# A change to a kernel

A Trainium2 kernel in Tile. Each change is traced through the code before it is run; then its result is given, and at the end why.

## The inputs

From the reference program:

~~~python
D_MODEL = 1024
BATCH = 1
SEQ = 256
DEPTH = 2
N_MIXERS = 2
N_GLA_LAYERS = (DEPTH + 1) // 2
N_SB_LAYERS = DEPTH // 2
D_FF = 2816
EPS = 1e-6
GLA_HEADS = 4
GLA_DK = D_MODEL // 2
GLA_DV = D_MODEL
GLA_HK = GLA_DK // GLA_HEADS
GLA_HV = GLA_DV // GLA_HEADS
GLA_GATE_RANK = 16
GLA_GATE_TAU = 16.0
GLA_CHUNK = 64
GLA_IN_COLS = GLA_DK + GLA_DK + GLA_DV + GLA_DV + GLA_GATE_RANK
SB_HEADS = 16
SB_HD = D_MODEL // SB_HEADS
SB_QBLOCK = 128
SB_IN_COLS = 3 * D_MODEL
DEPTH_2 = 1
D_MIX = D_MODEL
D_CONV = D_MIX // 2
D_ATTN = D_MIX - D_CONV
CONV_WIDTH = 3
CONV_GROUPS = 8
HEAD_DIM = 64
V_DIM = 2 * HEAD_DIM
N_HEADS = D_ATTN // V_DIM
Q_WIDTH = N_HEADS * 2 * HEAD_DIM
D_IN = 3 * D_CONV + 2 * Q_WIDTH + N_HEADS * V_DIM
Q_BLOCK = 128
N_EXPERT_GROUPS = 4
EXPERTS_PER_GROUP = 8
TOP_K = 2
D_EXPERT = D_MODEL // 2
_drawn_inputs = setup_inputs
def setup_inputs(seed=0):
    out = dict(first_inputs(seed))
    for name, value in second_inputs(seed + 1).items():
        if name != "x":
            out[name + "_2"] = value
    return out
def setup_inputs(seed=0):
    import zlib
    import numpy as np
    out = dict(_drawn_inputs(seed))
    spreads = {}
    factors = {'conv_out_g_2': 12.511,
     'q_norm_g_2': 4.094,
     'k_norm_g_2': 4.936,
     'lambda_k2_2': 3.907,
     'attn_subln_g_2': 13.408,
     'lambda_q1_2': 2.948,
     'ffn_norm_g_2': 5.352}
    for name, (base, spread) in spreads.items():
        noise = np.random.default_rng([zlib.crc32(name.encode()), seed]).standard_normal(out[name].shape)
        drawn = base * np.exp(spread * noise) if base else spread * noise
        out[name] = __import__('jax').numpy.asarray(drawn.astype(out[name].dtype))
    for name, factor in factors.items():
        out[name] = (out[name] * factor).astype(out[name].dtype)
    return out
~~~

## The kernel

This version passes the check below. Parts that the changes do not touch are left out, as marked.

~~~python
import math
from contextlib import ExitStack
import numpy as np
import concourse.bass as bass
import concourse.tile as tile
from concourse import mybir
F32 = mybir.dt.float32
F32R = mybir.dt.float32r
BF16 = mybir.dt.bfloat16
I32 = mybir.dt.int32
U8 = mybir.dt.uint8
AF = mybir.ActivationFunctionType
OP = mybir.AluOpType
AX = mybir.AxisListType
P = 128
T = 256
D = 1024
ND = D // P
DFF = 2816
NF = DFF // P
EPS = 1e-6
TW = 2048
NE = 32
SL = 64
# ... lines 25 to 32 stand in the diff
C0 = 4
EXPERT = ["w_exp_gate_2", "w_exp_up_2", "w_exp_down_2"]
def weight_plan():
    plan = []
    def ffn(which, l):
        for j in range(NF // 2 + 1):
            if j < NF // 2:
                plan.append(("gu", which, l, 2 * j))
                plan.append(("gu", which, l, 2 * j + 1))
            if j > 0:
                plan.append(("dn", which, l, j - 1))
    def cols(name, l, lo, hi):
        for c in range(lo, hi, 256):
            plan.append(("col", name, l, c))
    ffn("ffn1", 0)
    cols("gla_w_in", 0, 0, 3072)
    cols("gla_w_out", 0, 0, 1024)
    ffn("ffn2", 0)
    ffn("ffn1", 1)
    for g in range(4):
        for s in range(3):
            cols("sb_w_in", 0, s * 1024 + g * 256, s * 1024 + g * 256 + 256)
    cols("sb_w_out", 0, 0, 1024)
    ffn("ffn2", 1)
    for s in (3, 4):
        cols("w_in_2", 0, s * 512, s * 512 + 512)
    for g in range(2):
        for s in (0, 2, 1):
            cols("w_in_2", 0, s * 512 + g * 256, s * 512 + g * 256 + 256)
    cols("w_in_2", 0, 2560, 3072)
    cols("w_out_2", 0, 0, 1024)
    for e in range(NE + 1):
        if e < NE:
            plan.append(("ex", "w_exp_gate_2", e, 0))
            plan.append(("ex", "w_exp_gate_2", e, 1))
        for name, i in (("w_exp_down_2", e - 1), ("w_exp_up_2", e)):
            if 0 <= i < NE:
                plan.append(("ex", name, i, 0))
                plan.append(("ex", name, i, 1))
    return plan
def weight_places(plan):
    n = len(plan) - 6 * NE
    return [n + 6 * k[2] + EXPERT.index(k[1]) * 2 + k[3] if k[0] == "ex" else i for i, k in enumerate(plan)]
def pack_weights(inp, plan):
    out = np.empty((len(plan), P, TW), np.float32)
    for n, (kind, name, l, j) in zip(weight_places(plan), plan):
        if kind == "gu":
            o = out[n].reshape(P, ND, 2, P)
            for s, part in enumerate(("_w_gate", "_w_up")):
                w = inp[name + part][l][:, j * P:(j + 1) * P]
                o[:, :, s, :] = w.reshape(ND, P, P).transpose(1, 0, 2)
        elif kind == "dn":
            w = inp[name + "_w_down"][l][j * 256:(j + 1) * 256]
            out[n].reshape(P, 2, D)[:] = w.reshape(2, P, D).transpose(1, 0, 2)
        elif kind == "col":
            w = inp[name][l][:, j:j + 256]
            out[n].reshape(P, ND, 256)[:] = w.reshape(ND, P, 256).transpose(1, 0, 2)
        else:
            w = inp[name][0][l // 8, l % 8]
            k = w.shape[0] // 2
            w = w[j * k:(j + 1) * k]
            out[n].reshape(P, k // P, w.shape[1])[:] = w.reshape(k // P, P, w.shape[1]).transpose(1, 0, 2)
    return out
def chan(v):
    return v.reshape(-1, P).T
SMALL = [("ffn1_norm", 16), ("mix_norm", 16), ("ffn2_norm", 16), ("final_norm", 8), ("attn_norm_g_2", 8),
         ("ffn_norm_g_2", 8), ("gla_o_norm", 2), ("conv_w_2", 12), ("conv_out_g_2", 4), ("q_norm_g_2", 1),
         ("k_norm_g_2", 1), ("attn_subln_g_2", 1), ("lam", 256), ("lr", ND * 16), ("gk", 512), ("wr", ND * 36)]
def small_offsets():
    off, o = {}, 0
    for n, w in SMALL:
        off[n] = (o, w)
        o += w
    return off, o
def pack_small(inp):
    off, width = small_offsets()
    out = np.zeros((P, width), np.float32)
    def put(name, a):
        o, w = off[name]
        out[:a.shape[0], o:o + w] = a
# ... lines 113 to 126 left out
CONST = [("ident", P), ("ntri", P), ("before", P), ("negs", P), ("negc", P), ("half", 2), ("stack", SL),
         ("iota64", SL), ("slot", 1), ("down32", NE)]
# ... lines 129 to 134 left out
def make_const():
# ... lines 136 to 153 left out
    put("down32", np.broadcast_to(64.0 - np.arange(NE)[None, :], (P, NE)))
    return out
def make_masks():
    p, f = np.arange(P)[:, None], np.arange(P)[None, :]
    ms = [p == f]
    for m in (64, 32, 16, 8, 4, 2, 1):
        t = f[:, f[0] % (2 * m) >= m]
        ms.append((p // (2 * m) == t // (2 * m)) & (p % (2 * m) < m))
    return np.concatenate(ms, axis=1).astype(np.float32)
# ... lines 163 to 165 left out
class Feed:
# ... lines 167 to 198 left out
    def load_pieces(self, between):
        r = self.pool.tile([P, TW], F32, name="raw", tag="raw", bufs=self.rb)
        src, n = self.wts[self.places[self.nl]], len(between)
        w = TW // n
        for i, load in enumerate(between):
            if load is not None:
                load()
            self.nc.sync.dma_start(out=r[:, i * w:(i + 1) * w], in_=src[:, i * w:(i + 1) * w])
# ... lines 207 to 255 left out
def body(ctx, tc, xin, small, cst, masks, groups, wts, out):
# ... lines 257 to 261 left out
    base = ctx.enter_context(tc.tile_pool(name="base", bufs=1))
    psum = ctx.enter_context(tc.tile_pool(name="psum", bufs=4, space=PS))
    ctx.enter_context(tc.manual_schedule())
    mm = nc.tensor.matmul
    xT = base.tile([P, ND, T], F32, name="xT")
    sm = base.tile([P, swid], F32, name="sm")
    ct = base.tile([P, cwid], F32, name="ct")
    g0 = base.tile([P, ND], F32, name="g0")
    feed = Feed(nc, base, wts, plan, 4, 4)
# ... lines 271 to 283 left out
    ones = base.tile([P, 2], F32, name="ones")
    nc.gpsimd.memset(ones, 1.0)
    one = ones[:, 0:1]
    ident = C("ident")
    hhi = base.tile([P, ND, T], F32R, name="hhi")
    hlo = base.tile([P, ND, T], F32R, name="hlo")
    ssq = base.tile([P, 2, 512], F32, name="ssq")
    rt = base.tile([P, 2], F32, name="rt")
    rb = base.tile([P, T], F32, name="rb")
# ... lines 293 to 295 left out
    def banks(name):
        return half2["pool"].tile([P, 2, 512], F32, name=name, tag="two", bufs=2)
# ... lines 298 to 305 left out
    def rsqrt_steps(pool, src, n, scale, name, dst=None):
        v = src
        if scale is not None:
            v = pool.tile([P, n], F32, name=name + "v", tag=f"nv{n}", bufs=2)
            nc.vector.tensor_scalar(v, src, scale, EPS, op0=OP.mult, op1=OP.add)
            yield
        y = pool.tile([P, n], F32, name=name + "y", tag=f"ny{n}", bufs=2)
        t = pool.tile([P, n], F32, name=name + "t", tag=f"nt{n}", bufs=2)
        nc.vector.tensor_scalar(t.bitcast(I32), v.bitcast(I32), 1, None, op0=OP.arith_shift_right)
        yield
        nc.vector.tensor_scalar(y.bitcast(I32), t.bitcast(I32), -1.0, float(0x5F3759DF), op0=OP.mult, op1=OP.add)
        yield
        for k in range(3):
            nc.vector.scalar_tensor_tensor(t, y, -0.5, y, op0=OP.mult, op1=OP.mult)
            yield
            nc.vector.tensor_mul(t, t, v)
            yield
            o = y if dst is None or k < 2 else dst
            nc.vector.scalar_tensor_tensor(o, t, 1.5, y, op0=OP.add, op1=OP.mult)
            if k < 2:
                yield
        return o
    def rsqrt(pool, src, n, scale, name, dst=None):
        steps = rsqrt_steps(pool, src, n, scale, name, dst)
# ... lines 330 to 339 left out
    def squares(j, engine=nc.gpsimd):
        src = xT[:, 2 * j:2 * j + 2, :].rearrange("p c t -> p (c t)")
        if j == 0:
            nc.scalar.activation(ssq[:, 0, :], src, AF.Square)
        else:
            nc.scalar.activation(ssq[:, 1, :], src, AF.Square)
            (engine if j < 3 else nc.vector).tensor_add(ssq[:, 0, :], ssq[:, 0, :], ssq[:, 1, :])
        if j == 3:
            fold(ssq[:, 0, :])
    def fold(s):
        nc.vector.tensor_add(s[:, :T], s[:, :T], s[:, T:])
    held = {}
    def stats_sums(ms=None):
        if ms is None:
            ms = bank("ms")
        held["ms"] = ms
        for tb in range(2):
            mm(ms[:, tb:tb + 1], lhsT=ssq[:, 0, tb * P:tb * P + P], rhs=one, start=True, stop=True)
        rsqrt(base, ms[:, 0:2], 2, 1.0 / D, "rs", rt)
    def spread(dst, col):
        for tb in range(2):
            mm(dst[:, tb * P:(tb + 1) * P], lhsT=col(tb).to_broadcast([P, P]), rhs=ident, start=True, stop=True)
    def stats_spread():
        b = held["ms"][:, T:]
        spread(b, lambda tb: rt[:, tb:tb + 1])
        nc.vector.tensor_copy(rb, b)
    def finish(j, acc, g, engine=nc.gpsimd):
        x2 = xT[:, 2 * j:2 * j + 2, :].rearrange("p c t -> p (c t)")
        nc.vector.tensor_add(x2, x2, acc)
# ... lines 369 to 373 left out
    def mm3(o, whi, wlo, xhi, xlo, start, stop):
        mm(o, lhsT=whi, rhs=xhi, start=start, stop=False, skip_group_check=True)
        mm(o, lhsT=whi, rhs=xlo, start=False, stop=False, skip_group_check=True)
        mm(o, lhsT=wlo, rhs=xhi, start=False, stop=stop, skip_group_check=True)
# ... lines 378 to 381 left out
    def ffn(which, l, gnext, at=0):
        with tc.tile_pool(name="ffn", bufs=2) as pool, tc.tile_pool(name="ffna", bufs=1, space=PS) as pacc:
            acc = four(pacc, "acc")
            act = {}
            tables(SILU)
            def gu(f):
# ... lines 388 to 396 left out
                if f == at:
                    stats_sums(acc[3])
# ... lines 399 to 414 left out
            def down(tiles, j):
                for f, hi, lo in tiles:
                    for c in (2 * j, 2 * j + 1):
                        mm3(acc[j][:, (c % 2) * T:(c % 2 + 1) * T], hi[:, c * P:(c + 1) * P], lo[:, c * P:(c + 1) * P],
                            *act[f], f == 0 and c % 2 == 0, f == NF - 1 and c % 2 == 1)
            def dtile(j):
                hi, lo = feed.take(("dn", which, l, j))
                return [(2 * j + s, hi[:, s * D:(s + 1) * D], lo[:, s * D:(s + 1) * D]) for s in range(2)]
# ... lines 423 to 440 left out
            for q in range(4):
                down(last[3:] if q < 2 else last, q)
                finish(q, acc[q], gnext)
    def out_proj(name, rows, gnext, early=None, mid=None, ahead=True):
        mid = iter(mid or ())
        done = []
        def part(q, hi, lo, acc, cs, first, last):
            for c in cs:
                for s in range(2):
                    o = c * 256 + s * P
                    mm3(acc[:, s * T:(s + 1) * T], hi[:, o:o + P], lo[:, o:o + P], *rows(c),
                        first and c == cs[0] and s == 0, last and c == cs[-1] and s == 1)
        late = [c for c in range(ND) if c not in (early or ())]
        held = []
        for q in range(4):
            t = feed.take(("col", name, 0, q * 256))
            acc = bank("acco")
            if early and q < 3:
                part(q, *t, acc, early, True, False)
                held.append((q, t, acc))
# ... lines 461 to 471 left out
                for hq, ht, hacc in held:
# ... lines 473 to 481 left out
            else:
                part(q, *t, acc, (early or []) + late, True, True)
                if q < 3:
                    feed.ahead()
                    finish(q, acc, gnext)
                else:
                    finish(q, acc, gnext, nc.vector if early else nc.gpsimd)
# ... lines 489 to 505 left out
        for tb in range(2):
# ... lines 507 to 515 left out
        for tb in range(2):
# ... lines 517 to 520 left out
    def gla(gnext):
        with tc.tile_pool(name="gla", bufs=1) as pool, tc.tile_pool(name="glaa", bufs=1, space=PS) as pacc:
# ... lines 523 to 531 left out
            vt = pool.tile([P, 2, D], F32, name="vt")
# ... lines 533 to 537 left out
            rs = gT[:, 0:4, :].rearrange("p c t -> p (c t)")
# ... lines 539 to 543 left out
            nc.gpsimd.memset(rs, 1.0)
            nc.gpsimd.memset(rs.rearrange("p (n k) -> p n k", k=K)[:, :, 0:1], 0.0)
# ... lines 546 to 569 left out
            zb = banks("zb")
# ... lines 571 to 581 left out
            nc.vector.tensor_tensor_scan(flat(bT), rs, flat(w0), 0.0, OP.mult, OP.add)
# ... lines 583 to 610 left out
            def scores(n, ka, qa):
                b = banks("sc")
# ... lines 613 to 631 left out
            def value(j):
                proj_v(("col", "gla_w_in", 0, 1024 + j * 256), lambda tb, b: nc.scalar.activation(
                    vt[:, tb, j * 256:(j + 1) * 256], b, AF.Copy, scale=rt[:, tb:tb + 1]))
# ... lines 635 to 671 left out
            for h in range(H):
                b = bank("o") if h % 2 == 0 else banks("o")[:, 0, :]
# ... lines 674 to 683 left out
            def head_sums():
                for tb in range(2):
                    for h in range(H):
                        o = (h % 2) * 512 + tb * P
                        mm(oss[:, tb * 4 + h:tb * 4 + h + 1], lhsT=flat(sq[h // 2])[:, o:o + P], rhs=one, start=True,
# ... lines 689 to 704 left out
            bcs = [bank("obc")[:, :T], bank("obc")[:, :T], banks("obc")[:, 0, :T], banks("obc")[:, 0, :T]]
# ... lines 706 to 720 left out
    def sb(gnext):
        with tc.tile_pool(name="sb", bufs=2) as pool, tc.tile_pool(name="sba", bufs=1, space=PS) as pacc:
# ... lines 723 to 729 left out
            nc.gpsimd.memset(nones, -1.0)
            ntri = C("ntri")
            rb2 = rb[:, None, :].to_broadcast([P, 2, T])
            W3 = 3 * P
            def pair(b):
                return b.rearrange("p (s t) -> p s t", s=2)
            def scores(hc, qg, kg):
                z = banks("z")
                for k in range(2):
                    ps = slice(64 * k, 64 * k + 64)
                    mm(z[:, k, :T], lhsT=kg[ps, hc, :P], rhs=qg[ps, hc, :], start=True, stop=False, skip_group_check=True)
                for k in range(2):
                    ps = slice(64 * k, 64 * k + 64)
                    mm(z[:, k, T:W3], lhsT=kg[ps, hc, P:], rhs=qg[ps, hc, P:], start=False, stop=False,
                       skip_group_check=True)
                for k in range(2):
                    mm(z[:, k, :P], lhsT=cb[:, 0, :], rhs=cb[:, 1, :], start=False, stop=False, skip_group_check=True)
                    mm(z[:, k, T:W3], lhsT=cb[:, 0, :], rhs=cb[:, 1, :], start=False, stop=False, skip_group_check=True)
                e = pool.tile([P, 2, W3], F32, name="e", bufs=2)
                nc.scalar.activation(e, z[:, :, :W3], AF.Abs)
                nc.scalar.activation(e, e, AF.Exp, scale=-1.0)
                nc.scalar.activation(e, e, AF.Ln, bias=1.0)
                nc.vector.scalar_tensor_tensor(e, z[:, :, :W3], 0.0, e, op0=OP.max, op1=OP.add)
                return z, e
            def weights(z, e):
                for k in range(2):
                    mm(z[:, k, :T], lhsT=ntri, rhs=e[:, k, :T], start=False, stop=False, skip_group_check=True)
                    mm(z[:, k, P:T], lhsT=nones, rhs=e[:, k, T:], start=False, stop=False, skip_group_check=True)
                    mm(z[:, k, T:W3], lhsT=ntri, rhs=e[:, k, T:], start=False, stop=True, skip_group_check=True)
                w = pool.tile([P, 2, W3], F32, name="w", bufs=2)
                nc.scalar.activation(w, z[:, :, :W3], AF.Exp)
                return w
            def heads_out(n, hc, w, vg):
                o = bank("o")
                for k in range(2):
                    ps = slice(64 * k, 64 * k + 64)
                    vs = slice((2 * hc + k) * 64, (2 * hc + k) * 64 + 64)
                    mm(o[ps, :T], lhsT=vg[:, 0, vs], rhs=w[:, k, :T], start=True, stop=False)
                    mm(o[ps, P:T], lhsT=vg[:, 1, vs], rhs=w[:, k, T:], start=False, stop=True)
                nc.scalar.activation(ohi[:, n, :], o[:, :T], AF.Copy)
                nc.vector.tensor_sub(olo[:, n, :], o[:, :T], ohi[:, n, :].bitcast(F32))
            def attention(g, qg, kg, vg):
                ze = [scores(hc, qg, kg) for hc in range(2)]
                yield
                ws = [weights(*x) for x in ze]
                yield
                for hc in range(2):
                    heads_out(2 * g + hc, hc, ws[hc], vg)
                yield
            steps = iter(())
            tables(EXPLN)
            for g in range(4):
                qg = pool.tile([P, 2, T], F32, name="qg")
                kg = pool.tile([P, 2, T], F32, name="kg")
                vg = pool.tile([P, 2, T], F32, name="vg")
                def q_out(b):
                    nc.vector.scalar_tensor_tensor(qg, pair(b), 0.125, rb2, op0=OP.mult, op1=OP.mult)
                bq = proj_t(("col", "sb_w_in", 0, g * 256), post=q_out if g else lambda b: stats_sums(), first=g == 0)
                next(steps, None)
                def k_out(b):
                    if not g:
                        q_out(bq)
                    nc.vector.tensor_mul(kg, pair(b), rb2)
                proj_t(("col", "sb_w_in", 0, 1024 + g * 256), post=k_out, mid=stats_spread if g == 0 else None)
                next(steps, None)
                proj_v(("col", "sb_w_in", 0, 2048 + g * 256), lambda tb, b: nc.scalar.activation(
                    vg[:, tb, :], b, AF.Copy, scale=rt[:, tb:tb + 1]))
                next(steps, None)
                steps = attention(g, qg, kg, vg)
            next(steps, None)
            out_proj("sb_w_out", lambda c: (ohi[:, c, :], olo[:, c, :]), gnext, early=list(range(6)), mid=steps)
    def final_pair(j):
        cut_pair(j, g12)
        hf = h32.rearrange("p (b c) t -> p b (c t)", b=4)
        a, b = (ssq[:, 0, :], ssq2) if j == 0 else (ssq[:, 1, :], hf[:, 1, :]) if j % 2 else (hf[:, 2, :], hf[:, 3, :])
        nc.scalar.activation(a, xT[:, 2 * j:2 * j + 2, :].rearrange("p c t -> p (c t)"), AF.Square)
        for c in (2 * j, 2 * j + 1):
            nc.scalar.activation(b[:, (c % 2) * T:(c % 2 + 1) * T], xT[:, c, :], AF.Square,
                                 scale=S("final_norm", c, c + 1))
        if j:
# ... lines 810 to 818 stand in the diff
            H4 = (P, 4, T)
            qk = [pool.tile(H4, F32, name=n) for n in ("q2", "k2")]
            sq = pool.tile(H4, F32, name="sq2")
            vt = pool.tile([P, 2, 512], F32, name="vt2")
            yT = pool.tile(H4, F32, name="yT")
            oT = pool.tile(H4, F32, name="oT")
            mhi = pool.tile([P, ND, T], F32R, name="mhi")
            mlo = pool.tile([P, ND, T], F32R, name="mlo")
            cb = pool.tile([P, 2, P], BF16, name="cb2")
            rb1, rbb = ssq[:, 1, :T], ssq[:, 1, T:]
            sel = pool.tile([2 * ND, ND * P], F32, name="sel")
            nc.sync.dma_start(out=sel, in_=groups)
            nlam = pool.tile([P, 4], F32, name="nlam")
            gq = pool.tile([P, 2], F32, name="gq")
            rt1 = pool.tile([P, 2], F32, name="rt1")
            nc.gpsimd.tensor_copy(cb[:, 0, :], ident)
            nc.gpsimd.tensor_copy(cb[:, 1, :], C("negc"))
            rb2 = rb[:, None, :].to_broadcast([P, 2, T])
            half = C("half")
            g1 = S("final_norm")
            def pair(b):
                return b.rearrange("p (s t) -> p s t", s=2)
            def stats2():
# ... lines 842 to 850 stand in the diff
                nc.vector.scalar_tensor_tensor(v[:, 2:4], ms[:, 2:4], 1.0 / D, v[:, 2:4], op0=OP.mult, op1=OP.add)
                y = rsqrt(pool, v, 4, None, "rs4")
                nc.vector.tensor_copy(rt1, y[:, 0:2])
                nc.vector.tensor_copy(rt, y[:, 2:4])
            def spread2():
                b = bank("bc")
                spread(b, lambda tb: rt[:, tb:tb + 1])
                spread(b[:, T:], lambda tb: rt1[:, tb:tb + 1])
                nc.vector.tensor_copy(rb, b[:, :T])
                nc.vector.tensor_copy(rb1, b[:, T:])
            def group_sums(ss, n, i, src):
                for tb in range(2):
                    o = (tb * n + i) * 2
                    mm(ss[:, o:o + 2], lhsT=src[:, tb * P:(tb + 1) * P], rhs=half, start=True, stop=True)
            def rows64(r, n, name):
                b = bank(name)
                for tb in range(2):
                    nc.tensor.transpose(b[:2 * n, tb * P:(tb + 1) * P], r[:, tb * 2 * n:(tb + 1) * 2 * n], ident)
                rT = pool.tile([2 * n, T], F32, name=name)
                nc.scalar.activation(rT, b[:2 * n, :T], AF.Copy)
                return rT
            def spread64(dst, rT, n, i):
                mm(dst, lhsT=sel[:2 * n, i * P:(i + 1) * P], rhs=rT, start=True, stop=True)
            def lam():
                for k in range(2):
                    nc.vector.scalar_tensor_tensor(sq[:, 0, :64], S("lam", 128 * k, 128 * k + 64), 1.0,
                                                   S("lam", 128 * k + 64, 128 * k + 128), op0=OP.mult, op1=OP.mult,
                                                   accum_out=nlam[:, k:k + 1])
                nc.scalar.activation(nlam[:, 0:2], nlam[:, 0:2], AF.Exp)
                nc.vector.tensor_sub(nlam[:, 2:3], nlam[:, 1:2], nlam[:, 0:1])
                nc.vector.tensor_scalar(nlam[:, 2:3], nlam[:, 2:3], -LAM_INIT, None, op0=OP.add)
                nc.vector.tensor_scalar(gq[:, 0:1], S("q_norm_g_2"), 0.125, None, op0=OP.mult)
                nc.vector.tensor_scalar(gq[:, 1:2], S("attn_subln_g_2"), 1.0 - LAM_INIT, None, op0=OP.mult)
            q, k = qk
            q_w, v_w, c_w = 1536, 2560, 1024
            ss = {}
            def head_scores(h0):
                parts = (slice(0, P), slice(P, 3 * P))
                out = []
                for h in (h0, h0 + 1):
                    b = banks("s2")
                    for m in range(2):
                        ps = slice(64 * m, 64 * m + 64)
                        mm(b[:, m, 0:P], lhsT=q[ps, h, 0:P], rhs=k[ps, h, 0:P], start=True, stop=False,
                           skip_group_check=True)
                    for m in range(2):
                        ps = slice(64 * m, 64 * m + 64)
                        mm(b[:, m, P:3 * P], lhsT=q[ps, h, P:], rhs=k[ps, h, :], start=False, stop=False,
                           skip_group_check=True)
                    for m in range(2):
                        for o in (0, 2 * P):
                            mm(b[:, m, o:o + P], lhsT=cb[:, 0, :], rhs=cb[:, 1, :], start=False, stop=True,
                               skip_group_check=True)
                    mx = pool.tile([P, 16], F32, name="mx", bufs=2)
                    for tb, ts in enumerate(parts):
                        nc.vector.reduce_max(mx[:, 2 * tb:2 * tb + 2], b[:, :, ts], axis=AX.X)
                    nc.vector.tensor_scalar(mx[:, 4:8], mx[:, 0:4], -1.0, None, op0=OP.mult)
                    out.append((b, mx))
                ps = []
                for b, mx in out:
                    p = pool.tile([P, 2, 3 * P], F32, name="p", bufs=4)
                    for tb, ts in enumerate(parts):
                        for m in range(2):
                            i = 2 * tb + m
                            nc.scalar.activation(p[:, m, ts], b[:, m, ts], AF.Exp, bias=mx[:, 4 + i:5 + i],
                                                 accum_out=mx[:, 8 + i:9 + i])
                    ps.append((p, mx))
                return ps
            def differences(ps):
                parts = (slice(0, P), slice(P, 3 * P))
                for p, mx in ps:
                    nc.vector.reciprocal(mx[:, 12:16], mx[:, 8:12])
                    m3 = mx[:, 12:16].rearrange("p (b m) -> p b m", m=2)
                    nc.vector.tensor_mul(m3[:, :, 1:2], m3[:, :, 1:2], nlam[:, 2:3][:, None, :].to_broadcast([P, 2, 1]))
                    for tb, ts in enumerate(parts):
                        i = 12 + 2 * tb
                        nc.scalar.activation(p[:, 1, ts], p[:, 1, ts], AF.Copy, scale=mx[:, i + 1:i + 2])
                        nc.vector.scalar_tensor_tensor(p[:, 0, ts], p[:, 0, ts], mx[:, i:i + 1], p[:, 1, ts], op0=OP.mult,
                                                       op1=OP.add)
                return [p for p, _ in ps]
# ... lines 931 to 944 left out
            def cut(c, src):
                nc.scalar.activation(mhi[:, c, :], src, AF.Copy)
                nc.vector.tensor_sub(mlo[:, c, :], src, mhi[:, c, :].bitcast(F32))
# ... lines 948 to 967 left out
            def value(j, mid=None, post=None):
                proj_v(("col", "w_in_2", 0, v_w + 256 * j), lambda tb, b: nc.scalar.activation(
                    vt[:, tb, j * 256:(j + 1) * 256], b, AF.Copy, scale=rt[:, tb:tb + 1]), mid, post)
# ... lines 971 to 1017 left out
            def out_sums(h0):
                os = bank("os")
                for h in range(2):
                    for tb in range(2):
                        i = 2 * h + tb
                        mm(os[:, i:i + 1], lhsT=sq[:, h0 + h, tb * P:(tb + 1) * P], rhs=one, start=True, stop=True)
# ... lines 1024 to 1034 left out
            residual(2)
            ss = bank("ss")
            for n, src in enumerate((sq, oT)):
                for c in range(4):
                    group_sums(ss, 8, 4 * n + c, src[:, c, :])
            r = rsqrt(pool, ss[:, :32], 32, 1.0 / 64, "rq")
            conv_c(0, u, lambda: held.update(rq=rows64(r, 8, "rqT")))
            ysq = conv_b(0)
            bq = [banks("qb") for _ in range(2)]
            for c in range(4):
                for n in range(2):
                    spread64(bq[c // 2][:, c % 2, n * T:(n + 1) * T], held["rq"], 8, 4 * n + c)
            for c in range(4):
                for n in range(2):
                    nc.vector.scalar_tensor_tensor(qk[n][:, c, :], qk[n][:, c, :],
                                                   gq[:, 0:1] if n == 0 else S("k_norm_g_2"),
                                                   bq[c // 2][:, c % 2, n * T:(n + 1) * T], op0=OP.mult, op1=OP.mult)
            u = conv_x(1)
            p = head_scores(0)
            rc0 = conv_sums(0, ysq)
            p = differences(p)
            def next_heads():
                held["rc"] = rows64(rc0, 2, "rcT")
                held["p"] = head_scores(2)
                held["aT"] = [turned(h, x) for h, x in enumerate(p)]
            conv_c(1, u, next_heads, lambda: held.update(p=differences(held["p"])))
            aT = held["aT"]
            p = held["p"]
            ysq = conv_b(1, lambda: conv_norm(0, conv_spread(held["rc"])))
            aT += [turned(2 + h, x) for h, x in enumerate(p)]
            value(0, lambda: held.update(rc=conv_sums(1, ysq)))
            head_out(0, aT[0])
            head_out(1, aT[1])
            def sums():
                held.update(rc=rows64(held["rc"], 2, "rcT"), r01=out_sums(0))
            def last_heads():
                b = conv_spread(held["rc"])
                head_out(2, aT[2])
                head_out(3, aT[3])
                conv_norm(1, b)
                for _ in feed.halves(1, nc.gpsimd):
                    pass
            value(1, sums, last_heads)
            r23 = out_sums(2)
            def tail():
                out_norm(0, held["r01"])
                yield
                out_norm(2, r23)
                yield
                residual(3)
            out_proj("w_out_2", lambda c: (mhi[:, c, :], mlo[:, c, :]), gnext, early=[0, 1, 2, 3], mid=tail(), ahead=False)
    def router_pair(j):
        if j > 1:
            logits(j - 2)
        for c in (2 * j, 2 * j + 1):
            nc.scalar.activation(h32[:, c, :], xT[:, c, :], AF.Copy, scale=S("ffn_norm_g_2", c, c + 1))
        src = xT[:, 2 * j:2 * j + 2, :].rearrange("p c t -> p (c t)")
        if j == 0:
            held["lb"] = banks("lb")
            nc.scalar.activation(ssq[:, 0, :], src, AF.Square)
        else:
            nc.scalar.activation(ssq[:, 1, :], src, AF.Square)
            if j < 3:
                nc.gpsimd.tensor_add(ssq[:, 0, :], ssq[:, 0, :], ssq[:, 1, :])
    def logits(j):
        lb = held["lb"]
        for c in (2 * j, 2 * j + 1):
            for tb in range(2):
                mm(lb[:, 0, tb * 36:tb * 36 + 36], lhsT=h32[:, c, tb * P:(tb + 1) * P], rhs=S("wr", c * 36, c * 36 + 36),
                   start=(c == 0 and tb == 0), stop=(c == ND - 1), skip_group_check=True)
    def turned_tokens():
        out = {}
        for hf in range(2):
            for tb in range(2):
                b = bank("tr")
                for c in range(4):
                    nc.tensor.transpose(b[:, c * P:(c + 1) * P], h32[:, 4 * hf + c, tb * P:(tb + 1) * P], ident)
                out[tb, hf] = b
        return out
    def route():
# ... lines 1115 to 1142 stand in the diff
            return room[:, at[0] - 2 * w:at[0]].rearrange("p (t w) -> p t w", t=2)
        def do(f, /, *a, **k):
            f(*a, **k)
            if ready:
                next(norm, None)
        lg = lb[:, :72].rearrange("p (t n) -> p t n", t=2)
        gl, el = lg[:, :, 0:4], lg[:, :, 4:36]
        m1, m2, m3, gx, gh, ge, gs = (small(4) for _ in range(7))
        ex, h1, h2, tmp = (small(NE) for _ in range(4))
        sel = S("lr", 0, NE).bitcast(BF16).rearrange("p (t w) -> p t w", t=2)
        dn = C("down32")
        def first(dst, src, top, tmp, w):
            for tb in range(2):
                V.scalar_tensor_tensor(tmp[:, tb], src[:, tb], top[:, tb], dn[:, :w], op0=OP.is_equal, op1=OP.mult)
            do(V.reduce_max, m3[:, :, 0], tmp, axis=AX.X)
            do(V.tensor_tensor, dst, tmp, m3[:, :, 0:1].to_broadcast([P, 2, w]), op=OP.is_equal)
        ready = False
        do(V.reduce_max, m1[:, :, 0], gl, axis=AX.X)
        first(gh, gl, m1[:, :, 0:1], gx, 4)
        do(V.tensor_scalar, gx, gh, 2e30, -1e30, op0=OP.mult, op1=OP.add)
        ready = True
        for tb in range(2):
            V.tensor_tensor(ex[:, tb].rearrange("p (g e) -> p g e", g=4), el[:, tb].rearrange("p (g e) -> p g e", g=4),
                            gx[:, tb][:, :, None].to_broadcast([P, 4, 8]), op=OP.min)
        do(V.reduce_max, m2[:, :, 0], ex, axis=AX.X)
        first(h1, ex, m2[:, :, 0:1], tmp, NE)
        do(V.scalar_tensor_tensor, ex, h1, -3e30, ex, op0=OP.mult, op1=OP.add)
# ... lines 1170 to 1177 stand in the diff
        for _ in norm:
            pass
        def tokens(tb, hf):
            o = slice(hf * 512, hf * 512 + 512)
            nc.scalar.activation(nhi[:, tb, o], tr[tb, hf], AF.Copy, scale=rt[:, tb:tb + 1])
            V.scalar_tensor_tensor(nlo[:, tb, o], tr[tb, hf], rt[:, tb:tb + 1], nhi[:, tb, o].bitcast(F32),
                                   op0=OP.mult, op1=OP.subtract)
        def powers():
            for tb in range(2):
                nc.scalar.activation(ge[:, tb, :], gs[:, tb, :], AF.Exp, bias=m1[:, tb, 1:2], scale=rt[:, tb:tb + 1],
                                     accum_out=m1[:, tb, 2:3])
                nc.scalar.activation(m2[:, tb, 2:3], m2[:, tb, 2:3], AF.Exp, scale=rt[:, tb:tb + 1])
        def weigh():
            V.tensor_scalar(m2[:, :, 3:4], m2[:, :, 2:3], 1.0, None, op0=OP.add)
            V.tensor_mul(m2[:, :, 3:4], m2[:, :, 3:4], m1[:, :, 2:3])
            V.reciprocal(m3[:, :, 1:2], m2[:, :, 3:4])
            V.tensor_mul(m3[:, :, 2:3], m3[:, :, 1:2], m2[:, :, 2:3])
            V.tensor_mul(h1, h1, m3[:, :, 1:2].to_broadcast([P, 2, NE]))
            V.tensor_mul(h2, h2, m3[:, :, 2:3].to_broadcast([P, 2, NE]))
            V.tensor_add(comb, h1, h2)
        def places():
            wg = bank("wg")
            for tb in range(2):
                mm(wg[:, 0:NE], lhsT=bcount[:, 1, :], rhs=sel[:, tb, :], start=(tb == 0), stop=(tb == 1))
            for tb in range(2):
                nc.tensor.transpose(wg[:NE, (1 + tb) * P:(2 + tb) * P], sv[:, tb, :], ident)
            V.tensor_copy(svT, wg[:NE, P:3 * P])
            V.tensor_scalar(h1, sv, float(CAP + 1), None, op0=OP.is_ge)
            V.tensor_mul(rest, h1, comb)
            V.reduce_max(m3[:, 0, 3:4], wg[:, 0:NE], axis=AX.X)
            V.tensor_copy(most, m3[0:1, 0, 3:4])
        V.scalar_tensor_tensor(sv, rk.rearrange("p (t e) -> p t e", t=2), 1.0, sel, op0=OP.add, op1=OP.mult)
        V.tensor_copy(gs, gl)
        carry(3)
        V.tensor_mul(m1[:, :, 1], m1[:, :, 0], rt)
        V.tensor_scalar(m1[:, :, 1], m1[:, :, 1], -1.0, None, op0=OP.mult)
        V.tensor_sub(m2[:, :, 2], m2[:, :, 1], m2[:, :, 0])
        pq0 = one_hot(0, late)
        for hf in range(2):
            for tb in range(2):
                tokens(tb, hf)
            if hf == 0:
                powers()
        return acc, pq0, weigh, places
    def one_hot(q, pool):
        pq = pool.tile([P, 2, 4, SL], F32R, name="pq", bufs=1)
        for tb in range(2):
            nc.vector.tensor_tensor(pq[:, tb], C("iota64")[:, None, :].to_broadcast([P, 4, SL]),
                                    sv[:, tb, 4 * q:4 * q + 4][:, :, None].to_broadcast([P, 4, SL]), op=OP.is_equal)
        return pq
    def moe(pool, acc, pq0, weigh, places):
        nhi = hhi.rearrange("p c t -> p (c t)").rearrange("p (b d) -> p b d", b=2)
        nlo = hlo.rearrange("p c t -> p (c t)").rearrange("p (b d) -> p b d", b=2)
        V = nc.vector
        X, CS = {}, {}
        def gather_steps(q):
            pq = one_hot(q, pool if q % 2 else late) if q else pq0
            yield
            for i in range(2):
                X[2 * q + i] = pool.tile([P, 2, ND, 2, SL], F32R, name="xg", bufs=3)
            for c in range(ND):
                b = bank("xb")
                for k, src in ((0, nhi), (1, nlo)):
                    for tb in range(2):
                        mm(b[:, k * T:(k + 1) * T], lhsT=src[:, tb, c * P:(c + 1) * P],
                           rhs=pq[:, tb].rearrange("p e s -> p (e s)"), start=(tb == 0), stop=(tb == 1))
                b4 = b.rearrange("p (k i e s) -> p i e k s", k=2, i=2, e=2)
                for i in range(2):
                    if q == 0 and c % 2 == EVP:
                        V.tensor_copy(X[i][:, :, c], b4[:, i])
                    else:
                        nc.scalar.activation(X[2 * q + i][:, :, c], b4[:, i], AF.Copy)
                if c % 2 and (c < ND - 1 or q == 0):
                    yield
            b = bank("cb")
            for e in range(4):
                for k in range(2):
                    for tb in range(2):
                        mm(b[k * SL:(k + 1) * SL, e:e + 1], lhsT=pq[:, tb, e, :].bitcast(F32),
                           rhs=comb[:, tb, 4 * q + e:4 * q + e + 1], start=(tb == 0), stop=(tb == 1))
# ... lines 1258 to 1261 left out
        W = D // 2
        feed.spare = [t.rearrange("p c t -> p (c t)") for t in (h32, xT)]
        def gate_up(name, e, then=()):
# ... lines 1265 to 1275 left out
            s = ssq[:, int(name == "w_exp_up_2"), :]
            nc.scalar.activation(s, b, AF.Copy)
            next(iter(then), None)
            if e < NE - 1 or name == "w_exp_gate_2":
# ... lines 1280 to 1295 left out
        def down(e, a):
            cs = CS[e // 4][:, e % 4:e % 4 + 1]
            b = bank("ptb")
            mm(b[:, :T], lhsT=idb[:, e:e + 1].to_broadcast([NE, P]), rhs=svT, start=True, stop=True)
# ... lines 1300 to 1302 left out
            yhi = pool.tile([P, D], F32R, name="yhi", bufs=1)
            ylo = pool.tile([P, D], F32R, name="ylo", bufs=1)
            a, s3 = a
            hi, lo = feed.take(("ex", "w_exp_down_2", e, 0))
            for k in range(2):
                for f in range(2):
                    for n, w in enumerate((hi, lo)):
                        mm(ys[k], lhsT=a[:, f].rearrange("p k s -> p (k s)"), rhs=w[:, f * D + k * W:f * D + k * W + W],
                           start=(f == 0 and n == 0), stop=False, skip_group_check=True)
            feed.ahead()
            w = feed.take(("ex", "w_exp_down_2", e, 1))
            for k in range(2):
                for f in range(2):
                    mm(ys[k][:SL], lhsT=s3[:, 2 + f, :], rhs=w[:, f * D + k * W:f * D + k * W + W], start=False,
                       stop=(f == 1), skip_group_check=True)
# ... lines 1318 to 1323 left out
        def scatter(e, pt, yhi, ylo):
            for c in range(ND):
                for n, y in enumerate((yhi, ylo)):
                    mm(acc[c // 2][:, (c % 2) * T:(c % 2 + 1) * T], lhsT=y[:, c * P:(c + 1) * P], rhs=pt,
                       start=False, stop=(e == NE - 1 and c % 2 == 1 and n == 1),
                       skip_group_check=True)
# ... lines 1330 to 1338 left out
        for e in range(NE + 1):
            if e == 4:
                reg = nc.values_load(most, min_val=0, max_val=T)
            if e < NE:
# ... lines 1343 to 1346 left out
            if e < NE:
                us = gate_up("w_exp_up_2", e, then)
            if e == NE - 1:
# ... lines 1350 to 1352 left out
            if e < NE - 1:
                a = act(e, gs, us)
                if e % 4 == 1 and 4 < e < NE - 4:
                    gat = gather_steps(e // 4 + 1)
                    next(gat)
        for j in range(4):
            x2 = xT[:, 2 * j:2 * j + 2, :].rearrange("p c t -> p (c t)")
            if j % 2:
                V.tensor_copy(x2, acc[j])
            else:
                nc.scalar.activation(x2, acc[j], AF.Copy)
            nc.sync.dma_start(out=out[:, 2 * j:2 * j + 2, :], in_=xT[:, 2 * j:2 * j + 2, :])
        return reg
    def moe_rest(reg):
        V = nc.vector
        with tc.If(reg > CAP), tc.tile_pool(name="rest", bufs=1) as pool:
            nhi = hhi.rearrange("p c t -> p (c t)")
            nlo = hlo.rearrange("p c t -> p (c t)")
            tok = pool.tile([P, D], F32, name="tok")
            hT = h32
            for tb in range(2):
                V.tensor_add(tok, nhi[:, tb * D:(tb + 1) * D].bitcast(F32), nlo[:, tb * D:(tb + 1) * D].bitcast(F32))
# ... lines 1375 to 1380 left out
            b = bank("rs")
            for tb in range(2):
                nc.tensor.transpose(b[:NE, tb * P:(tb + 1) * P], rest[:, tb, :], ident)
            rT = pool.tile([NE, T], F32, name="rT")
            V.tensor_copy(rT, b[:NE, :T])
            rD = tc.dram_tile([NE, T], F32, name="rD")
            nc.sync.dma_start(out=rD, in_=rT)
            first = len(plan) - 6 * NE
            wex = wts[first:].rearrange("(e s) p w -> e s p w", s=6)
            with tc.For_i(0, NE, 1) as e:
# ... lines 1391 to 1407 left out
                for c in range(ND):
                    b = bank("yr")
                    for f in range(4):
                        o = (f % 2) * D + c * P
# ... lines 1412 to 1444 left out
    ssq2 = h32[:, 0:2, :].rearrange("p c t -> p (c t)")
    sv = late.tile([P, 2, NE], F32, name="sv")
    comb = late.tile([P, 2, NE], F32, name="comb")
    rest = late.tile([P, 2, NE], F32, name="rest")
    most = late.tile([1, 1], I32, name="most")
    svT = late.tile([NE, T], BF16, name="svT")
    idb = late.tile([NE, NE], BF16, name="idb")
    bcount = late.tile([P, 2, P], BF16, name="bcount")
    nc.gpsimd.tensor_copy(idb, ident[:NE, :NE])
    nc.gpsimd.tensor_copy(bcount[:, 0, :], C("before"))
# ... lines 1455 to 1461 left out
    with tc.tile_pool(name="moe", bufs=1) as pool:
# ... lines 1463 to 1481 left out
def kernel(**inputs):
# ... lines 1483 to 1489 left out
    return np.ascontiguousarray(y.transpose(1, 0, 2).reshape(D, T).T)[None]
~~~

## The check

Each version is built for the chip and then run in the instruction-level simulator with its race detector on. The run must end, and the outputs must be finite and agree with the reference within bounds. A version can fail by a data race, a semaphore race, a deadlock, NaN or inf, wrong values, a read of memory that it has not written, or a refusal by the build. The simulator fills memory that was never written with NaN and refuses most reads of bytes that still belong to an earlier tile. Tile gives a tile its slot at its first write; tiles of one tag take their slots in the order in which the code first writes them, while other ready work may be reordered; a deadlock over slots is found when the kernel is built. The race detector takes semaphore waits and drains, with what follows from them, as order. Queue order serves between TensorE's matmuls and transposes, except in the row-tile case below; on another engine it does not order a compute instruction's write after an earlier compute instruction's read, whatever the distance. It also counts as data races, when nothing orders them, two engines on one PSUM bank and 32-partition quadrant, reads included; two matmuls from different row tiles of one tiling mode into one bank and quadrant; and two Pool instructions in which different Q7 cores both read or both write the same 16 partitions, the cores being counted from each operand's start partition. A wait on an engine's compute instruction covers its earlier compute instructions. Most reads of SBUF or PSUM bytes last written under another tensor's name are refused, padding included.

## Change 1, to the kernel above

~~~diff
--- before.py
+++ after.py
@@ -25,8 +25,7 @@
 CAP = 64
 LAM_INIT = 0.8 - 0.6 * math.exp(-0.3 * 0)
 STOP = None
-F2 = 0
-RM = 1
+AT = 0
 NC3 = 1
 EVP = 1
 L0 = 4
@@ -810,9 +809,6 @@
             engine = nc.gpsimd if j < 3 else nc.vector
             engine.tensor_add(ssq[:, 0, :], ssq[:, 0, :], a)
             engine.tensor_add(ssq2, ssq2, b)
-            if F2 and j == 3:
-                fold(ssq[:, 0, :])
-                fold(ssq2)
     def mix2(gnext):
         with tc.tile_pool(name="mix", bufs=1) as pool:
             half2["pool"] = plate
@@ -842,9 +838,9 @@
                 ms = bank("ms")
                 for k, src in ((0, ssq[:, 0, :]), (1, ssq2)):
                     for tb in range(2):
-                        for h in range(2 - F2):
+                        for h in range(2):
                             o = h * T + tb * P
-                            mm(ms[:, 2 * k + tb:2 * k + tb + 1], lhsT=src[:, o:o + P], rhs=one, start=(h == 0), stop=(h == 1 - F2))
+                            mm(ms[:, 2 * k + tb:2 * k + tb + 1], lhsT=src[:, o:o + P], rhs=one, start=(h == 0), stop=(h == 1))
                 v = pool.tile([P, 4], F32, name="v4")
                 nc.vector.tensor_scalar(v[:, 0:2], ms[:, 0:2], 1.0 / D, EPS, op0=OP.mult, op1=OP.add)
                 nc.vector.tensor_scalar(v[:, 2:4], v[:, 0:2], EPS, None, op0=OP.mult)
@@ -1115,28 +1111,29 @@
         V = nc.vector
         nhi = hhi.rearrange("p c t -> p (c t)").rearrange("p (b d) -> p b d", b=2)
         nlo = hlo.rearrange("p c t -> p (c t)").rearrange("p (b d) -> p b d", b=2)
+        b = banks("acc")
+        lb = held["lb"][:, 0, :]
+        acc = [b[:, 0, :], b[:, 1, :], held["lb"][:, 1, :], lb]
+        ms = acc[1][:, 0:2]
+        def sums(k):
+            for tb in range(2):
+                for h in range(2):
+                    mm(ms[:, tb:tb + 1], lhsT=ssq[:, k, h * T + tb * P:h * T + tb * P + P], rhs=one,
+                       start=(k == 0 and tb == 0 and h == 0), stop=(k == 1 and h == 1), skip_group_check=True)
         logits(2)
+        sums(0)
         logits(3)
+        sums(1)
         cuts = [feed.halves(1, nc.gpsimd) for _ in range(3)]
         for _ in range(2):
             for cut in cuts:
                 next(cut)
         tr = turned_tokens()
-        lb = held["lb"][:, 0, :]
-        ms = lb[:, 128:]
-        for tb in range(2):
-            for k in range(2):
-                for h in range(2):
-                    mm(ms[:, tb:tb + 1], lhsT=ssq[:, k, h * T + tb * P:h * T + tb * P + P], rhs=one,
-                       start=(k == 0 and h == 0), stop=(k == 1 and h == 1))
-        norm = rsqrt_steps(base, ms[:, 0:2], 2, 1.0 / D, "rs", rt)
-        b = banks("acc")
-        acc = [b[:, 0, :], b[:, 1, :], held["lb"][:, 1, :], lb]
+        norm = rsqrt_steps(base, ms, 2, 1.0 / D, "rs", rt)
         def carry(j):
             mm(acc[j], lhsT=ident, rhs=xT[:, 2 * j:2 * j + 2, :].rearrange("p c t -> p (c t)"), start=True, stop=False,
                skip_group_check=True)
         carry(0)
-        carry(1)
         at, room = [0], S("gk")
         def small(w):
             at[0] += 2 * w
@@ -1170,8 +1167,9 @@
         do(V.reduce_max, m2[:, :, 1], ex, axis=AX.X)
         first(h2, ex, m2[:, :, 1:2], tmp, NE)
         V.tensor_add(sel, h1, h2)
+        carry(1)
         carry(2)
-        rk = ms[:, 2 * NE:4 * NE]
+        rk = lb[:, 128:128 + 2 * NE]
         for k, (before, src) in enumerate(((0, 0), (1, 0), (0, 1))):
             mm(rk[:, min(k, 1) * NE:min(k, 1) * NE + NE], lhsT=bcount[:, before, :], rhs=sel[:, src, :],
                start=(k < 2), stop=(k != 1))
~~~

### Trace

1. Hunks, in order.
 - Constants: `F2 = 0` and `RM = 1` go, `AT = 0` comes.
 - `final_pair`: the `if F2 and j == 3` folds of `ssq[:, 0, :]` and `ssq2` go.
 - `stats2`: `range(2 - F2)` becomes `range(2)`, and `stop=(h == 1 - F2)` becomes `stop=(h == 1)`; bank "ms".
 - `route`, top: `banks("acc")` (tag "two", 2 slots) is taken before `logits(2)`. `ms` moves from `lb[:, 128:]` to `acc[1][:, 0:2]`. The eight sum matmuls are split into `sums(0)` and `sums(1)` around `logits(3)`, with one start and `skip_group_check`. `carry(1)` is removed from behind `carry(0)`.
 - `route`, later: `carry(1)` now stands before `carry(2)`, and `rk` becomes `lb[:, 128:192]` instead of `lb[:, 192:256]`.

2. Constants. With F2 = 0 the deleted branch in `final_pair` never ran. In `stats2`, 2 - 0 = 2 and 1 - 0 = 1, so the emitted matmuls are identical. Printed lines show no other use of `F2` or `RM`. An omitted line could name one, but no printed line shows it. `AT` has no printed reader, and an unchanged omitted line reading it would already have failed before. Nothing is emitted differently here.

3. Accumulation in `sums`. The output is `ms[:, tb:tb + 1]` on 128 partitions, column 0 or 1 of the `acc[1]` bank.
 - k=0, tb=0, h=0: start=True. Per the Trainium skill's PSUM page, this clears the bits of the 2 KiB bank over the written quadrants, here all four, then writes column 0 and sets its bit.
 - k=0, tb=0, h=1: no start, bit set, so it adds.
 - k=0, tb=1, h=0: no start. Is stale data added? Column 1's bit was cleared by the first matmul and no matmul has set it since, so this overwrites.
 - k=0, tb=1, h=1: adds.
 - k=1: all four add, with stop at h=1.
 Column 0 gets four terms over tokens 0..127 and column 1 four over tokens 128..255. The lhsT slices start at 0, 256 (tb=0) and 128, 384 (tb=1), as before. A second start at tb=1 would have cleared column 0's bit before k=1 added to it; the condition `tb == 0` prevents exactly that.

4. Interleaving with `logits(3)`. Its output is `lb[:, 0, ...]`, bank 0 of `held["lb"]`, while the sums lie in bank 1 of another tile. A start clears only its own bank. `logits` has its single start at c == 0, tb == 0, in `logits(0)` inside `router_pair(2)`, long before. Thus c = 6, 7 still add. All operands use 128 rows, so there are no differing row tiles, and TensorE order holds between the writes.

5. Sources of the sums. `router_pair` writes `ssq[:, 0, :]` at j=0, adds slot 1 on gpsimd at j=1 and j=2, and at j=3 writes only `ssq[:, 1, :]`. `sums(0)` therefore needs the j=2 gpsimd add, and `sums(1)` the j=3 Square. Does `sums(0)` read a partial sum? The j=2 add precedes `route` in the trace, just as it had to for the old reads, and it is a tracked read-after-write on a different engine, for which Tile makes the wait. No writer of `ssq` lies between the new and the old place: there are only `logits(3)`, the halves cuts and the transposes of `h32`.

6. Slot of `banks("acc")`. Tag "two" has two slots. `held["lb"]` holds one, and `b` takes the other. Its first write moves from `carry(0)` to the first matmul of `sums(0)`. Could this wait for something behind it on TensorE? Between the new place and the old one, `turned_tokens` calls only `bank("tr")`, and no other `banks(...)` call is printed there, so allocation order within the tag is unchanged. The previous occupant belongs to the mixer code traced before `route`; its accessors stand earlier in every queue. The earlier TensorE wait also depends on gpsimd's j=2 add, which stands ahead of the new `cuts`. No cycle is formed.

7. Life of `ms` against `carry(1)`. `carry(1)` does `start=True` over all 512 columns of `acc[1]` and destroys the sums. Is `ms` read first? `rsqrt_steps` is a generator, so creating `norm` emits nothing. Its first `next` emits `nc.vector.tensor_scalar(v, src, scale, EPS...)`, the only read of `src`, because scale is 1.0 / D. `do` advances it only when `ready`.
 Count after `ready = True`: `reduce_max` of `m2[:, :, 0]` gives 1; `first(h1...)` gives 2, total 3; the scalar_tensor_tensor, 4; `reduce_max`, 5; `first(h2...)`, 7. The read of `ms` comes with the first of those seven. The new `carry(1)` follows `V.tensor_add(sel, h1, h2)`, so the read precedes the overwrite in the trace and Tile makes TensorE wait for it. The leftover steps in `for _ in norm` touch only v, y, t and `rt`.
 With the old place of `carry(1)`, directly behind `carry(0)`, the read would have followed the overwrite; the move is what keeps this right.

8. Bank sharing between engines. VectorE reads `acc[1]` in the `v` step. TensorE may meanwhile run `carry(0)` on `acc[0]`, a different bank of `b`, and the next TensorE write to `acc[1]` is `carry(1)`, which is a tracked same-bank pair. VectorE reads `gl` and `el` from `lb`'s bank; the next TensorE write there is the `rk` group, which needs `sel`, produced after those reads. `carry(2)` goes to `held["lb"][:, 1, :]`, another bank. No unordered pair appears.

9. `rk`. Logits occupy columns 0..71 and `rk` 128..191, width 64, inside 512. The reshape `p (t e)` with t=2 gives e=32, matching `sv`. Trips: k=0 writes 128..159 with start and stop; k=1 writes 160..191 with start; k=2 adds there and stops. The k=1 start clears the bit of 128..159 but not its data, and nothing adds there again. `V.tensor_copy(gs, gl)` later reads columns 0..3 and 36..39: their bits are clear but their data is kept, as the skill says only bits are cleared. It stands before `carry(3)` overwrites the bank, and the `sv` computation reading `rk` also precedes `carry(3)`.

10. Group check. The `rk` matmuls lack `skip_group_check` and follow the logits group in `lb`. Could the simulator see an open group? The removed sum matmuls, also unskipped, used to follow that same group directly in this bank. That gives the same transition, now with `rk` as the newcomer. The new sums, whose tb=1 opens without start, do carry `skip_group_check=True`.

11. Final accumulators. `acc[0..3]` each receive one start=True carry of `xT` pairs before `moe` scatters with start=False: `carry(0)`, `carry(1)`, `carry(2)` and `carry(3)` all remain. Columns 0 and 1 of `acc[1]` are overwritten by `carry(1)`, so no sum of squares leaks into the output, and `carry(1)` sets bits on all 512 columns, so scatter adds. `xT` is not written in between: the output copies and the spare feed in `moe` come later.

12. Legality and space. The sum matmuls keep fp32 operands from SBUF and write fp32 PSUM; VectorE's `tensor_scalar` has one PSUM input. No tile is added.

13. Weighing. No fault was found. The riskiest new access is the statistic held in `acc[1]`, later overwritten by `carry(1)`. It is closed by the first `next(norm, None)` after `ready = True`, ahead of that carry, and by the start condition `k == 0 and tb == 0 and h == 0`. The remaining risk is an unprinted use of `RM` or `F2`. The forecast is a pass.

Verdict before the run: it passes the check (chance of passing: 92 in 100).

### Result

The version passed the check.

## Why change 1 passed

A near version produced NaN or inf:

~~~text
NonfiniteError: rsy_12450 has 118 nan elements, 46.09375%
~~~

From that version to this one:

~~~diff
--- before.py
+++ after.py
@@ -1135,5 +1135,4 @@
                skip_group_check=True)
         carry(0)
-        carry(1)
         at, room = [0], S("gk")
         def small(w):
@@ -1169,4 +1168,5 @@
         first(h2, ex, m2[:, :, 1:2], tmp, NE)
         V.tensor_add(sel, h1, h2)
+        carry(1)
         carry(2)
         rk = lb[:, 128:128 + 2 * NE]
~~~

The easiest break is the life of the sums of squares, which now sit in `acc[1][:, 0:2]`. `carry(1)` writes that whole bank with `start=True`, so it must be traced after the only read of `ms`, the first step of `rsqrt_steps`. That function is a generator: `norm = rsqrt_steps(base, ms, 2, 1.0 / D, "rs", rt)` emits nothing. The read comes with the first `next(norm, None)` in `do` once `ready = True`, at the `reduce_max` into `m2[:, :, 0]`. Here `carry(1)` follows `V.tensor_add(sel, h1, h2)`, after seven such advances, so Tile makes the matmul wait for the read.

The near version had `carry(1)` right behind `carry(0)`, ahead of that read. Its `ms` then held `xT[:, 2, 0:2]`, a signed residual, in place of a sum of squares. The message names `rsy`, the `y` tile of this call, with 2 columns on 128 partitions: 118 of 256 elements is 46.09375%. Likely these are mostly the negative entries, whose bit-pattern start runs off.

The rule comes from the code: dependencies follow trace order, so an overwrite traced before the read is obeyed as written. The other risk, the bits of column 1, is closed by the single start at `k == 0 and tb == 0 and h == 0`. The PSUM page says a start clears bits over the whole bank, so the first term of column 1 overwrites and the later ones add.

On a chip. No chip run of this version is shown, and a pass in the simulator leaves that open.

The trace in hindsight. The forecast was right. Step 7 decided it: the generator's late first step against the moved `carry(1)`, including the remark that in the old place the read "would have followed the overwrite", which the near run bears out. Its count of seven advances holds on recount, as do the four terms per column in step 3 and the ranges 128..159 and 160..191 in step 9. Step 2 partly rested on left-out lines for `RM` and `F2`, and step 6 on the earlier users of tag "two". The pass settles both for the build and the simulator, and also step 10's doubt about the `rk` group following the logits group.

To carry over. When a small result is moved into a PSUM bank that a later `start=True` matmul fills, find where its read is really emitted, at the `next` that reaches it if a generator holds it, and check that the filling matmul is traced after that point.
